# A change to a kernel

A Trainium2 kernel in raw Bass. Each change is traced through the code before it is run; then its result is given, and at the end why.

## The inputs

From the reference program:

~~~python
D_MODEL = 2048
BATCH = 1
SEQ = 256
DEPTH = 1
MLA_HEADS = 8
MLA_Q_RANK = 512
MLA_KV_RANK = 256
MLA_NOPE_DIM = 128
MLA_ROPE_DIM = 64
MLA_QK_DIM = MLA_NOPE_DIM + MLA_ROPE_DIM
MLA_V_DIM = 128
MLA_WIDTH = MLA_HEADS * MLA_V_DIM
ROPE_THETA = 10000.0
Q_BLOCK = 128
NEG_INF = -1e30
GLA_HEADS = 4
GLA_VALUE_DIM = D_MODEL // 2
GLA_KEY_DIM = GLA_VALUE_DIM // 2
GLA_HEAD_K = GLA_KEY_DIM // GLA_HEADS
GLA_HEAD_V = GLA_VALUE_DIM // GLA_HEADS
GLA_GATE_RANK = 16
GLA_GATE_TAU = 16.0
GLA_CHUNK = 64
MIX_WIDTH = MLA_WIDTH + GLA_VALUE_DIM
IN_SPLITS = (MLA_Q_RANK, MLA_KV_RANK, MLA_ROPE_DIM,
             GLA_KEY_DIM, GLA_KEY_DIM, GLA_VALUE_DIM, GLA_GATE_RANK, GLA_VALUE_DIM)
IN_COLS = sum(IN_SPLITS)
D_FF = -(-8 * D_MODEL // (3 * 256)) * 256
N_MOD = 6
RMS_EPS = 1e-6
N_MEM = 256
NSA_HEADS = 16
NSA_GROUPS = 4
NSA_HPG = NSA_HEADS // NSA_GROUPS
HEAD_DIM = 64
NSA_WIDTH = NSA_HEADS * HEAD_DIM
KV_WIDTH = NSA_GROUPS * HEAD_DIM
CMP_LEN = 32
CMP_STRIDE = 16
def setup_inputs(seed=0):
    out = dict(first_inputs(seed))
    for name, value in second_inputs(seed + 1).items():
        if name != "x":
            out[name + "_2"] = value
    return out
def setup_inputs(seed=0):
    import zlib
    import numpy as np
    out = dict(_drawn_inputs(seed))
    spreads = {}
    factors = {'g_pre_mix': 2.747,
     'g_post_mix': 4.431,
     'g_q': 8.0,
     'g_kv': 7.691,
     'g_gla': 15.135,
     'g_pre_ffn': 4.171,
     'g_post_ffn': 18.768,
     'rel_bias_2': 2.868,
     'ln_mix_pre_2': 4.563,
     'ln_mix_post_2': 4.875,
     'ln_x_pre_2': 5.249,
     'ln_x_post_2': 14.878,
     'ln_mem_2': 3.442,
     'ln_ffn_pre_2': 3.566,
     'ln_ffn_post_2': 17.056,
     'cmp_pe_2': 24.174,
     'pool_scale_2': 5.413}
    for name, (base, spread) in spreads.items():
        noise = np.random.default_rng([zlib.crc32(name.encode()), seed]).standard_normal(out[name].shape)
        drawn = base * np.exp(spread * noise) if base else spread * noise
        out[name] = __import__('jax').numpy.asarray(drawn.astype(out[name].dtype))
    for name, factor in factors.items():
        out[name] = (out[name] * factor).astype(out[name].dtype)
    return out
~~~

## The kernel

This version passes the check below. Parts that the changes do not touch are left out, as marked.

~~~python
from contextlib import ExitStack, contextmanager
import numpy as np
import concourse.bass as bass
from concourse import mybir
F32 = mybir.dt.float32
F32R = mybir.dt.float32r
I32 = mybir.dt.int32
U32 = mybir.dt.uint32
ACT = mybir.ActivationFunctionType
ALU = mybir.AluOpType
AX = mybir.AxisListType
P = 128
SEQ, D, RB = 256, 2048, 2
KT = D // P
EPS = 1e-6
NEG = -1e30
MH, QR, KVR, NOPE, ROPE, VD = 8, 512, 256, 128, 64, 128
# ... lines 18 to 22 left out
Z_CQ, Z_CKV, Z_KR = 0, QR, QR + KVR
Z_QG = Z_KR + ROPE
Z_KG = Z_QG + GKEY
# ... lines 26 to 29 left out
ZCH = [(Z_VG + 640, 400), (Z_QG, GKEY), (Z_KG, GKEY), (Z_VG, 320), (Z_VG + 320, 320), (0, 416), (416, 416), (Z_RG, 512), (Z_RG + 512, 512)]
ZN = len(ZCH)
NH, NG, HD = 16, 4, 64
HPG = NH // NG
KVW = NG * HD
CL, CS, CHID = 32, 16, 128
NCMP = (SEQ - CL) // CS + 1
NCMP0 = (P - CL) // CS + 1
POOLW = (2, 4, 8, 16)
PG, PGW = 4, 256
# ... lines 40 to 43 left out
Z2W = Z2_M + 2 * D
Z2N = 8
Z2_PARTS = [(0, Z2_M // Z2N), (Z2_M, 2 * D // Z2N)]
# ... lines 47 to 53 left out
def unit(u):
    i, par, r = u // 4, (u % 4) // 2, u % 2
    return 8 * (i // 4) + 4 * par + i % 4, i, par, r
# ... lines 57 to 99 left out
class Slabs:
    def __init__(self):
        self.raw = self.lin = 0
# ... lines 103 to 105 left out
    def loop(self, i, count, praw, plin, i0=0):
        assert praw % 4 == 0 and plin % 2 == 0
        r, n = self.raw, self.lin
        self.i, self.i0, self.praw, self.plin = i, i0, praw, plin
        yield
        assert self.raw == r + praw and self.lin == n + plin, (self.raw - r, self.lin - n)
        self.i = None
        self.praw = self.plin = 0
        self.raw += praw * (count - 1)
# ... lines 115 to 117 left out
    def raws(self, ahead=0):
        return self.plus(self.raw + ahead, self.praw)
    def lins(self, ahead=0):
        return self.plus(self.lin + ahead, self.plin)
    def landed(self):
        return self.plus(16 * (self.raw // 4 + 1), 4 * self.praw)
    def next(self, linear=True):
        self.raw += 1
        self.lin += linear
# ... lines 127 to 152 left out
def build(nc, A, out):
    ctx = ExitStack()
    with ctx:
        named = {}
        def S(name):
            if name not in named:
                named[name] = ctx.enter_context(nc.semaphore(name))
            return named[name]
# ... lines 161 to 167 left out
        raw = sb("raw", [P, 4, 2048])
        wh = sb("wh", [P, 2, 2048], F32R)
        wl = sb("wl", [P, 2, 2048], F32R)
        X = sb("X", [P, RB, D])
# ... lines 172 to 187 left out
        cT = sb("cT", [P, KT])
# ... lines 189 to 201 left out
        ROWB = at("ROWB", [P, RB, D], zb)
        MEM = at("MEM", [P, RB, D], xt0)
# ... lines 204 to 206 left out
        JUNK = at("JUNK", [P, D], zb + 4 * 8192)
# ... lines 208 to 210 left out
        ACC = at("ACC", [P, D], zb + 4 * 13408)
# ... lines 212 to 215 left out
        G = at("G", [P, D], misc)
        XN = at("XN", [P, RB, D], xt1)
# ... lines 218 to 282 left out
        assert base[0] <= nc.sbuf_usable_end, (base[0], nc.sbuf_usable_end)
        def NSPROB(k):
            return Z2[:, k, Z2_KV:Z2_KV + 512] if k < 2 else nprob[:, k - 2, :]
        def QT(i, par, r):
            c0 = 256 * (i % 4) + P * r
            return Z2[HD * par:HD * par + HD, i // 4, c0:c0 + P]
        def KT2(g, n):
            return Z2[HD * (g % 2):HD * (g % 2) + HD, g // 2, Z2_KV + 512:Z2_KV + 1536].rearrange("p (b c) -> p b c", b=2)[:, :, 0:n]
        def band(g):
            return Z2[:, g // 2, 3 * P * (g % 2):3 * P * (g % 2) + 3 * P]
        def TMPP(g):
            return Z2[:, g % 2, Z2_KV:Z2_KV + 512]
        xqT = at("xqT", [P, XH, SEQ], xt0)
        xp = at("xp", [P, 2, 512], xt0 + 4 * 1024)
        xpT = at("xpT", [P, 2, 512], xt0 + 4 * 2048)
        rel_d = nc.dram_tensor("rel_scratch", [NH, P, REL_W], F32, kind="Internal").ap()
        def kview(w, rows):
            return w.rearrange("(t p) n -> p t n", p=P)
        W = {k: kview(A[k], None) for k in (
            "w_ada", "w_in", "w_uq", "w_uk", "w_uv", "w_out", "w_ffn_gate", "w_ffn_up", "w_ffn_down", "w_in_2",
            "w_br_attn_2", "w_br_pool_2", "w_mix_out_2", "w_xq_2", "w_xkv_2", "w_xo_2", "w_gate_2", "w_up_2",
            "w_down_2")}
        wpool = A["w_pool_2"].rearrange("g (t p) n -> p g t n", p=P)
        block = ctx.enter_context(nc.Block())
        slab_done, hi_made, slab_used, chunk_out = S("slab_done"), S("hi_made"), S("slab_used"), S("chunk_out")
        landed = [S(f"slab_landed{k}") for k in range(4)]
        @block.sync
        def _(sp):
            st = Slabs()
            def slab(src, parts, linear=True):
                r = st.raw
                if r >= 4:
                    sp.wait_ge(slab_done, st.raws(-3))
                n = int(np.prod(parts))
                dst = raw[:, r % 4, 0:n]
                if len(parts) == 2:
                    dst = dst.rearrange("p (t n) -> p t n", t=parts[0])
                if len(parts) == 3:
                    dst = dst.rearrange("p (g t n) -> p g t n", g=parts[0], t=parts[1])
                sp.dma_start(dst, src).then_inc(landed[r % 4], 16)
                st.next(linear)
            def ada(v, k):
                slab(W["w_ada"][:, k, v * D:(v + 1) * D], (D,), False)
            def cols(w, s, c0, width):
                slab(W[w][:, 4 * s:4 * s + 4, c0:c0 + width], (4, width))
            def load(name, dst, src, **how):
                sp.dma_start(dst, src, **how).then_inc(S(name), 16)
            load("con_in", CON[:, :], A["const"])
            load("pos_in", posi[:, :], A["positions"].rearrange("(r p) -> p r", p=P), allow_slow_non_contiguous=True)
            load("mem_in", MEM[:, :, :], A["mem_2"].rearrange("(r p) n -> p r n", p=P))
            at_row = 0
            for name, n in (("g_pre_mix", 16), ("g_pre_ffn", 16), ("ln_mix_pre_2", 16), ("ln_x_pre_2", 16),
                            ("ln_mem_2", 16), ("ln_ffn_pre_2", 16), ("c", 16), ("g_q", 4), ("g_kv", 2),
                            ("pool_scale_2", 8)):
                load("vec_in", VROW[at_row:at_row + n, :], A[name].rearrange("(t p) -> t p", p=P))
                at_row += n
            load("vec_in", BROW[0:96, :], A["b_ada"].rearrange("(t p) -> t p", p=P))
            load("vec_in", BROW[96:112, :], A["g_post_mix"].rearrange("(t p) -> t p", p=P))
            load("vec_in", BROW[112:128, :], A["g_post_ffn"].rearrange("(t p) -> t p", p=P))
# ... lines 342 to 356 stand in the diff
                for c in range(ZK):
# ... lines 358 to 369 stand in the diff
                    load("gla_in", wgu[0:GR, :], A["w_gate_up"])
                    load("gla_in", wgu[GR:GR + 1, :], A["b_gate"].rearrange("(a n) -> a n", a=1))
                    load("gla_in", ggla[:, :], A["g_gla"].partition_broadcast(P))
            for n in range(ZR):
                cols("w_in", n % 4, *ZCH[ZK + n // 4])
                if n in ADA_SHIFT:
                    ada(2, ADA_SHIFT.index(n))
                if n in ADA_NEXT:
                    ada(3, ADA_NEXT.index(n))
            for c in range(3):
                cols("w_uq", 0, 512 * c, 512)
                ada(3, 4 + c)
            slab(W["w_uk"], (2, 1024))
            ada(3, 7)
            slab(W["w_uv"], (2, 1024))
            for k in range(8, KT):
                ada(3, k)
            for c in range(4):
                for s in range(4):
                    cols("w_out", s, 512 * c, 512)
                    ada(4, 4 * c + s)
            def ffn(gate, up, down, extra):
                def ada_row(q):
                    if extra and st.i is not None and st.praw == 16:
                        slab(W["w_ada"][:, bass.ds(st.i * 4 + q, 1), 5 * D:6 * D], (1, D), False)
                def part(w, j):
                    for s in range(4):
                        src = bass.ds(j * 512, 512) if st.i is not None else slice(j * 512, j * 512 + 512)
                        slab(W[w][:, 4 * s:4 * s + 4, src], (4, 512))
                def part_down(j):
                    for n in range(4):
                        src = bass.ds(j * 4, 4) if st.i is not None else slice(j * 4, j * 4 + 4)
                        slab(W[down][:, src, 512 * n:512 * n + 512], (4, 512))
                        if n % 2:
                            ada_row(2 + n // 2)
                part(gate, 0)
                part(up, 0)
                for first, last, per in ((0, FN_ADA, 16), (FN_ADA, FN - 1, 12)) if extra else ((0, FN - 1, 12),):
                    with sp.Fori(first, last) as i, st.loop(i, last - first, per, 12, first):
                        part(gate, i + 1)
                        ada_row(0)
                        part(up, i + 1)
                        ada_row(1)
                        part_down(i)
                part_down(FN - 1)
            ffn("w_ffn_gate", "w_ffn_up", "w_ffn_down", True)
            def z2_cols(first, count, c0, width):
                with sp.Fori(first, first + count) as i, st.loop(i, count, 8, 8, first):
                    for c in range(2):
                        for s in range(4):
                            slab(W["w_in_2"][:, 4 * s:4 * s + 4, bass.ds(i * (2 * width) + (c0 + c * width), width)], (4, width))
            z2_cols(0, 2, *Z2_PARTS[0])
            sp.wait_ge(S("x_added"), added("y1"))
            for k in range(2):
                load("cmp_in", w2s[:, k, :], A["cmp_w2_2"][k])
                load("cmp_in", perow[CS * k:CS * k + CS, :].rearrange("l (h d) -> l h d", h=2),
                     A["cmp_pe_2"][k].rearrange("(h l) d -> l h d", h=2))
            for k in range(2):
# ... lines 428 to 430 left out
            sp.wait_ge(S("rel_out"), 16)
# ... lines 432 to 434 left out
            slab(wpool, (4, 2, 256))
            cols("w_br_attn_2", 0, 0, 512)
            sp.wait_ge(S("n_scored"), UNITS)
# ... lines 438 to 444 left out
            sp.wait_ge(S("turned"), TURN0["att"] + TURN_N["att"])
# ... lines 446 to 451 left out
            sp.wait_ge(S("x_added"), added("mix"))
# ... lines 453 to 456 left out
            sp.wait_ge(S("x_added"), added("xo"))
            load("gain_in", G[:, :], A["ln_ffn_post_2"].partition_broadcast(P))
            rows = out.rearrange("(r p) n -> p r n", p=P)
            for c in range(4):
                sp.wait_ge(S("x_added"), added("y2", c))
                load("stored", rows[:, :, 512 * c:512 * c + 512], X[:, :, 512 * c:512 * c + 512])
            sp.wait_ge(S("stored"), 16 * 4)
        @block.scalar
        def _(act):
# ... lines 466 to 468 left out
            def hi(width=2048):
                act.wait_ge(landed[st.raw % 4], st.landed())
                if st.lin >= 2:
                    act.wait_ge(slab_used, st.lins(-1))
                act.activation(wh[:, st.lin % 2, 0:width], raw[:, st.raw % 4, 0:width], ACT.Copy).then_inc(hi_made, 1)
                st.next()
            def skip(n=1):
                for _ in range(n):
                    st.next(False)
# ... lines 478 to 494 left out
            def post_root(name):
                j = NORMS.index(name)
                act.wait_ge(S("squared"), RB * j + RB)
                f(nstat[:, j, 1, :], nstat[:, j, 0, :], ACT.Sqrt, "rooted", scale=1.0 / D, bias=eps[:, 0:1])
# ... lines 499 to 530 left out
            f(cT[:, :], vT[:, V_C:V_C + 16], ACT.Silu, "c_gated")
# ... lines 532 to 535 left out
            norm_stats("x", lambda r: X[:, r, :], D)
# ... lines 537 to 543 left out
            norm_stats("mem", lambda r: MEM[:, r, :], D)
# ... lines 545 to 554 left out
            def z_evac(c, done):
                c0, width = ZCH[c]
                act.wait_ge(slab_used, done)
                for r in range(RB):
                    act.activation(Z[:, r, c0:c0 + width], PB[z_banks(c)[r]][:, 0:width], ACT.Silu if c0 >= Z_RG else ACT.Copy)\
# ... lines 560 to 622 left out
            def latent(name):
                c0, n = {"cq": (Z_CQ, QR), "ckv": (Z_CKV, KVR)}[name]
                return lambda r: Z[:, r, c0:c0 + n]
# ... lines 626 to 684 left out
            for h in range(MH + 2):
# ... lines 686 to 692 left out
                if 0 <= g < MH:
                    act.wait_ge(S("maxed"), RB * (g + 1))
                    for r in range(RB):
                        part = prob[:, g % 2, P * r:P * (2 * r + 1)]
                        f(part, part, ACT.Exp, "exped", bias=mst[:, g % 4, 0, r:r + 1], accum_out=mst[:, g % 4, 1, r:r + 1])
# ... lines 698 to 726 left out
            def ffn(k, pre, after, more, gain=None):
                if k == 0:
                    norm_stats(pre, lambda r: X[:, r, :], D, after)
                    norm_rows(pre, lambda r: X[:, r, :], lambda r: ROWB[:, r, :])
                turn_hi(pre, XTh, gain=gain, between=hi)
                if k:
                    norm_stats(pre, lambda r: X[:, r, :], D, after)
# ... lines 734 to 777 left out
            norm_stats("z2", lambda r: X[:, r, :], D, "y1")
# ... lines 779 to 791 left out
            def z2_evac(n):
                part, k = n // Z2N, n % Z2N
                c0, width = Z2_PARTS[part]
                for r in range(RB):
                    act.wait_ge(S("first_row"), n - 3) if r == 0 else act.wait_ge(slab_used, first + 4 * (n - 3))
                    act.activation(Z2[:, r, c0 + width * k:c0 + width * k + width], PB[r][:, 0:width], ACT.Copy,
# ... lines 798 to 815 left out
            def merge_gate(c0, n):
                act.wait_ge(chunk_out, RB * (CHUNK0["zin2"] + Z2N + (c0 + n) // 512))
                for r in range(RB):
                    part = Z2[:, r, Z2_M + c0:Z2_M + c0 + n]
                    f(part, part, ACT.Sigmoid, "merge_gated")
            for m in range(STEPS):
# ... lines 822 to 837 left out
                if m == STEP_K:
                    act.wait_ge(S("nk_turned"), 2)
                    for p in range(2):
                        for b in range(2):
                            c0 = Z2_KV + 512 * (1 + b)
                            f(Z2[:, p, c0:c0 + SEQ], PB[4 + p][:, SEQ * b:SEQ * b + SEQ], ACT.Copy, "nk_out")
                    for r in range(RB):
                        f(Z2[:, r, Z2_GL:Z2_U], Z2[:, r, Z2_GL:Z2_U], ACT.Sigmoid, "gates_out")
                if m == STEP_CS[-1]:
                    for r in range(RB):
                        act.wait_ge(S("c_shifted"), r + 1)
                        part = pcs[:, r, :, 0:(NCMP0, NCMP)[r]]
                        f(part, part, ACT.Exp, "c_exped")
# ... lines 851 to 882 left out
            norm_stats("xq", lambda r: X[:, r, :], D, "mix")
# ... lines 884 to 914 left out
        def _(pe):
            st = Slabs()
            def turn(name, src, ready, groups=None, after=None):
                ready()
                for b in groups or range(TURN_N[name]):
# ... lines 920 to 922 left out
                    elif g >= 2:
# ... lines 924 to 940 left out
            def slab_mm(banks, kts, width, first, last, lhs=None, half=False, row_free=None):
                hi_t, lo_t = lhs or (XTh, XTl)
                pe.wait_ge(slab_done, st.raws(1))
# ... lines 944 to 948 left out
                    for q, k in enumerate(kts):
                        rows = slice(P * r, P * r + P)
                        out_ = PB[banks[r]][:, 0:width]
                        pe.matmul(out_, hi_t[:, k, rows], w[0][:, q, :], start=first and q == 0, stop=False)
                        pe.matmul(out_, hi_t[:, k, rows], w[1][:, q, :], start=False, stop=False)
                        mm = pe.matmul(out_, lo_t[:, k, rows], w[0][:, q, :], start=False, stop=last and q == n - 1)
                    if half and r == 0:
                        mm.then_inc(S("first_row"), 1)
                mm.then_inc(slab_used, 1)
                st.next()
            def chunk(c, kts, width, skip=(0, 0, 0, 0), free=None, turning=None, ready=None):
                if free is not None:
                    pe.wait_ge(chunk_out, free)
                elif c >= 2:
                    pe.wait_ge(chunk_out, RB * (c - 1))
                n = len(kts) // 4
                def part(s):
                    if ready:
                        ready(s)
                    slab_mm((2 * (c % 2), 2 * (c % 2) + 1), kts[4 * s:4 * s + 4], width, s == 0, s == n - 1)
                    for _ in range(skip[s]):
                        st.next(False)
                if turning:
                    turn_into(*turning[:3], part, *turning[3:])
                else:
                    for s in range(n):
                        part(s)
            ALL = list(range(KT))
            def mod_sum(v):
                pe.wait_ge(slab_done, st.raws())
                pe.wait_ge(S("mod_ready"), v + 6)
                for k in range(KT):
                    mm = pe.matmul(PB[7][:, k:k + 1], ACC[:, P * k:P * k + P], ones[:, 0:1], start=True, stop=True)
                mm.then_inc(S("mod_sum"), 1)
            def gain_rows(banks):
                for b in range(4):
                    if b >= len(banks):
                        pe.wait_ge(S("g_out"), gain_rows.n + b - 1)
                    for k in range(4):
                        mm = pe.matmul(PB[banks[b % len(banks)]][:, P * k:P * k + P],
                                       gT[:, 4 * b + k:4 * b + k + 1].broadcast_to([P, P]), ident, start=True, stop=True)
                    mm.then_inc(S("g_wide"), 1)
                gain_rows.n += 4
            gain_rows.n = 0
            pe.wait_ge(S("con_in"), 16)
            pe.wait_ge(S("vec_in"), 16 * 13)
            pe.transpose(PB[0][:, 0:126], VROW[0:126, :], ident[0:126, 0:126]).then_inc(S("vec_turned"), 1)
            pe.transpose(PB[1][:, 0:P], BROW[:, :], ident).then_inc(S("vec_turned"), 1)
            pe.wait_ge(S("rel_bias_in"), 32)
            pe.transpose(PB[2][0:BUCKETS, 0:NH], rb16[:, :], ident[0:NH, 0:NH]).then_inc(S("rel_turned"), 1)
            pe.wait_ge(S("rel_turned_out"), 1)
            pe.matmul(PB[3][0:NH, 0:SEQ], rbT[:, :], onehot[:, :], start=True, stop=True).then_inc(S("rel_made"), 1)
            turn("mem", lambda r, k: MEM[:, r, P * k:P * k + P], lambda: pe.wait_ge(S("mem_in"), 16))
            turned_ready("mem")
            turn("x", lambda r, k: XN[:, r, P * k:P * k + P], lambda: pe.wait_ge(S("normed"), RB))
            def mod_parts(q):
                pe.wait_ge(slab_done, st.raws())
                for v in range(2):
# ... lines 1007 to 1013 stand in the diff
            def xkv(n):
                c, s = XKV[n]
                slab_mm((6, 7), ALL[4 * s:4 * s + 4], 512, s == 0, s == 3, lhs=(MTh, MTl))
            pe.wait_ge(S("rel_row"), 1)
            pe.wait_ge(S("vec_out"), 2)
            for _ in range(4):
                st.next(False)
            turned_ready("x")
            xkv(0)
            for _ in range(4):
                st.next(False)
            for q in range(4):
                mod_parts(q)
                xkv(2 * q + 1)
                pe.wait_ge(S("x_lo"), 2 * q + 2)
                for c in range(ZK):
                    slab_mm(z_banks(c), ALL[4 * q:4 * q + 4], ZCH[c][1], q == 0, q == 3)
                    if q < 3 and c < 2:
                        st.next(False)
                        st.next(False)
                if q == 1:
                    pe.wait_ge(chunk_out, RB)
                    for b in range(2):
                        for k in range(2):
                            for r in range(RB):
                                h = 2 * b + k
                                mm = pe.transpose(PB[6 + b][:, SEQ * k + P * r:SEQ * k + P * r + P],
                                                  TMP[:, r, XD * h:XD * h + XD], ident)
                        mm.then_inc(S("xk_turned"), 1)
                if q < 3:
                    st.next(False)
                    if q == 1:
                        pe.wait_ge(S("xk_out"), 2)
                    xkv(2 * q + 2)
                    for _ in range(3):
                        st.next(False)
            def a_turn():
                pe.wait_ge(chunk_out, RB * 3)
                for r in range(RB):
                    mm = pe.transpose(PB[6][0:GR, P * r:P * r + P], Z[:, r, Z_AG:Z_RG], ident)
                mm.then_inc(S("a_turned"), 1)
            def gate():
                pe.wait_ge(chunk_out, RB * 5)
                pe.wait_ge(S("gla_in"), 48)
                pe.wait_ge(S("a_out"), 2)
                for r in range(RB):
                    pe.matmul(PB[4 + r][:, :], aT[:, P * r:P * r + P], wgu[:, :], start=True, stop=True).then_inc(S("gate_in"), 1)
            def cumulated():
                pe.wait_ge(S("log_a"), RB)
                for bank, within in ((6, tri), (4, rev)):
                    for r in range(RB):
                        pe.matmul(PB[bank + r][:, :], within, la[:, r, :], start=True, stop=True).then_inc(S("cum"), 1)
            def decayed_whole():
                pe.wait_ge(S("edec_out"), RB)
                for h in range(GH):
                    for r in range(RB):
                        n = NCH * h + 2 * r
                        mm = pe.matmul(PB[4][:, n:n + 2], la[:, r, GK * h:GK * h + GK], tri[:, CH - 1:P:CH], start=True, stop=True)
                mm.then_inc(S("cum"), 1)
            def qk_turn():
# ... lines 1074 to 1076 left out
                for b in range(4):
                    c0 = (Z_QG, Z_KG)[b % 2]
                    for k in range(2):
                        for r in range(RB):
                            h = 2 * (b // 2) + k
                            mm = pe.transpose(PB[QK_BANK[b]][:, SEQ * k + P * r:SEQ * k + P * r + P],
                                              Z[:, r, c0 + GK * h:c0 + GK * h + GK], ident)
# ... lines 1084 to 1123 left out
            for n in range(ZR):
# ... lines 1125 to 1128 left out
                if n in ADA_SHIFT or n in ADA_NEXT:
                    st.next(False)
# ... lines 1131 to 1159 left out
            for c in range(3):
                chunk(CHUNK0["uq"] + c, [0, 1, 2, 3], 512)
                st.next(False)
            pe.wait_ge(S("gla_done"), RB * GH)
            pe.wait_ge(slab_done, st.raws(1))
# ... lines 1165 to 1175 left out
            st.next()
            st.next(False)
            pe.wait_ge(slab_done, st.raws(1))
# ... lines 1179 to 1190 left out
            st.next()
            st.next(False)
# ... lines 1193 to 1199 left out
            for t in range(MH + 3):
# ... lines 1201 to 1228 left out
                if t == MH + 1:
                    for _ in range(7):
                        st.next(False)
# ... lines 1232 to 1252 left out
            def ffn(k, pre):
                b0 = RB * FN * k
                y0 = 8 * (FN + 1) * k
                def gate_up(j):
                    for half in range(2):
# ... lines 1258 to 1268 left out
                        if st.praw == 16:
                            st.next(False)
# ... lines 1271 to 1280 left out
                def down(j):
                    pe.wait_ge(S("hid_lo"), j * 2 + (b0 + 2))
                    for n in range(4):
# ... lines 1284 to 1293 left out
                        if st.praw == 16 and n % 2:
                            st.next(False)
# ... lines 1296 to 1323 left out
            def raw_turn(b):
# ... lines 1325 to 1327 left out
                for k in range(2):
                    for r in range(RB):
                        c0 = Z2_KV + KVW * (b // 2) + HD * (2 * (b % 2) + k)
                        cols = slice(SEQ * k + P * r, SEQ * k + P * r + P)
                        pe.transpose(PB[4 + b][0:HD, cols], Z2[:, r, c0:c0 + HD], ident)
                        mm = pe.matmul(PB[4 + b][HD:2 * HD, cols], Z2[:, r, c0:c0 + HD], ident, start=True, stop=True)
# ... lines 1334 to 1341 left out
            def compressed():
                pe.wait_ge(S("gelued"), 2)
                for par in range(2):
                    mm = pe.matmul(PB[6][HD * par:HD * par + HD, 0:NG // 2 * NCMP].rearrange("p (q n) -> p q n", q=NG // 2),
                                   w2s[:, 0, :], hidT[:, 0, :].rearrange("p (q g n) -> p g q n", g=2, n=NCMP)[:, par, :, :],
# ... lines 1347 to 1363 left out
            def key_turn():
                pe.wait_ge(S("nq_out"), 4)
                pe.wait_ge(chunk_out, RB * (CHUNK0["zin2"] + 6))
                for p in range(2):
                    for b in range(2):
                        for r in range(RB):
                            c0 = Z2_KV + 512 * (1 + b) + P * p
                            mm = pe.transpose(PB[4 + p][:, SEQ * b + P * r:SEQ * b + P * r + P], Z2[:, r, c0:c0 + P], ident)
                    mm.then_inc(S("nk_turned"), 1)
            def scores(u):
                h, i, par, r = unit(u)
# ... lines 1375 to 1379 left out
                pe.matmul(PB[2 + u % 2][:, 0:2 * nk].rearrange("p (b n) -> p b n", b=2), QT(i, par, r), KT2(g, nk),
                          start=True, stop=True).then_inc(S("n_scored"), 1)
            def cmp_scores(r):
                pe.wait_ge(S("nq_out"), 4)
                n_c = (NCMP0, NCMP)[r]
                for u in range(r, UNITS, RB):
                    h, i, par, _ = unit(u)
                    c0 = 16 * (8 * r + i)
                    mm = pe.matmul(PB[7 - par][:, c0:c0 + n_c], QT(i, par, r), kcT[HD * par:HD * par + HD, h // HPG // 2, 0:n_c],
# ... lines 1389 to 1410 left out
            def weighted(u):
                h, i, par, r = unit(u)
# ... lines 1413 to 1419 left out
                for b in range(2):
                    for k in range(r + 1):
                        c0 = Z2_KV + KVW * (3 + 2 * b) + HD * g
                        blk_ = b * (r + 1) + k
                        pe.matmul(PB[7][:, HD * b:HD * b + HD], pT[:, u % 2, P * blk_:P * blk_ + P],
                                  Z2[:, k, c0:c0 + HD], start=k == 0, stop=k == r)
                pe.matmul(PB[7][:, 2 * HD:3 * HD], pcT[:, 2 * r + h // 8, :], vcb[:, h // 8, h % 8, :], start=True, stop=True)\
                    .then_inc(S("n_pv"), 1)
            def pool_mix(g):
# ... lines 1429 to 1431 left out
                elif g == 2:
# ... lines 1433 to 1435 left out
                for t in range(2):
                    c0 = Z2_U + PGW * g + P * t
                    bank = PB[POOL_BANK[g]]
                    pe.matmul(bank[:, SEQ * t:SEQ * t + SEQ], Z2[:, 0, c0:c0 + P], band(g)[:, 0:SEQ], start=True, stop=False,
                              skip_group_check=True)
                    pe.matmul(bank[:, SEQ * t + P:SEQ * t + SEQ], Z2[:, 1, c0:c0 + P], band(g)[:, SEQ:], start=False,
# ... lines 1442 to 1474 left out
            pe.wait_ge(slab_done, st.raws(1))
# ... lines 1476 to 1485 left out
            st.next()
# ... lines 1487 to 1543 left out
        def _(dve):
# ... lines 1545 to 1548 left out
            def lo(width=2048):
                dve.wait_ge(hi_made, st.lins(1))
                tt(wl[:, st.lin % 2, 0:width], raw[:, st.raw % 4, 0:width], f32(wh[:, st.lin % 2, 0:width]),
                   ALU.subtract).then_inc(slab_done, 1)
                st.next()
            def ada(k, k0=None):
                dve.wait_ge(landed[st.raw % 4], st.landed())
                if st.raw or st.i is not None:
                    dve.wait_ge(slab_done, st.raws())
                w = raw[:, st.raw % 4, :]
                if k0 is not None:
                    ins = dve.scalar_tensor_tensor(ACC[:, :], w, cT[:, bass.ds(k0 + k, 1)], ACC[:, :], ALU.mult, ALU.add)
                elif k == 0:
                    ins = dve.tensor_scalar(ACC[:, :], w, cT[:, 0:1], None, ALU.mult)
                else:
                    ins = dve.scalar_tensor_tensor(ACC[:, :], w, cT[:, k:k + 1], ACC[:, :], ALU.mult, ALU.add)
                ins.then_inc(slab_done, 1)
                st.next(False)
            def mod_fin(v):
# ... lines 1568 to 1571 left out
                elif v == 4:
# ... lines 1573 to 1616 left out
                        if b:
                            rest(b - 1)
                        if between and b in (4, 6, 8):
                            between()
                else:
                    for b in range(n):
                        rest(b) if gain is None else gained_rest(b)
                        if between and b in (3, 5, 7):
                            between()
            def norm_row2(name):
                j = NORMS.index(name)
                norm_inv(name)
                dve.wait_ge(S("rooted_inv"), j + 1)
                dst = XN if name == "x" else ROWB
                dve.tensor_scalar(dst[:, 1, :], X[:, 1, :], nstat[:, j, 2, 1:2], None, ALU.mult).then_inc(S("normed"), 1)
            def weigh(name, c):
                m = 4 * RB * POST.index(name) + RB * c
                for r in range(RB):
                    dve.wait_ge(S("part_sq"), m + r + 1)
                    y = ROWB[:, r, 512 * c:512 * c + 512]
                    tt(y, y, G[:, 512 * c:512 * c + 512], ALU.mult).then_inc(S("weighed"), 1)
            def add_normed(name):
                j, q = NORMS.index(name), POST.index(name)
                dve.wait_ge(S("part_sq"), 4 * RB * (q + 1))
                dve.tensor_reduce(nstat[:, j, 0, :], psq[:, q, :, :], AX.X, ALU.add).then_inc(S("squared"), RB)
                weigh(name, 3)
                norm_inv(name)
                dve.wait_ge(S("rooted_inv"), j + 1)
                dve.wait_ge(S("weighed"), 4 * RB * (q + 1))
                for c in range(4):
                    for r in range(RB):
                        x, y = (t[:, r, 512 * c:512 * c + 512] for t in (X, ROWB))
                        dve.scalar_tensor_tensor(x, y, nstat[:, j, 2, r:r + 1], x, ALU.mult, ALU.add).then_inc(S("x_added"), 1)
            dve.memset(eps[:, :], EPS).then_inc(S("zeroed"), 1)
            dve.memset(one[:, :], 1.0).then_inc(S("zeroed"), 1)
            dve.wait_ge(S("con_in"), 16)
            dve.wait_ge(S("pos_in"), 16)
            link(dve.tensor_copy(posf[:, :], posi[:, :]))
            a, t, m = (ropes[:, k, :, :, :] for k in range(3))
            for r in range(RB):
                for k in range(2):
                    link(dve.tensor_scalar(a[:, r, k, :], invf, posf[:, r:r + 1], None, ALU.mult))
            for k in range(2):
                link(dve.tensor_scalar(t[:, :, k, :], a[:, :, k, :], 1.0 / (2.0 * np.pi), 0.25 if k == 0 else 0.0, ALU.mult, ALU.add))
            link(dve.tensor_scalar(m, t, MAGIC, None, ALU.add))
            link(dve.tensor_scalar(t, m, -MAGIC, None, ALU.add))
            for q, part in enumerate(TWO_PI_PARTS):
                src, dst = ((a, m), (m, a), (a, m))[q]
                link(dve.scalar_tensor_tensor(dst, t, -part, src, ALU.mult, ALU.add))
            link(dve.tensor_scalar(m[:, :, 0, :], m[:, :, 0, :], np.pi / 2, None, ALU.add))
            dve.tensor_scalar(ang[:, :, :, :], m, 3.1415925, -3.1415925, ALU.min, ALU.max).then_inc(S("angle"), 1)
            for k in range(2):
                dve.wait_ge(S("vec_turned"), k + 1)
                n = (126, P)[k]
                dve.tensor_copy((vT, bT)[k][:, 0:n], PB[k][:, 0:n]).then_inc(S("vec_out"), 1)
            dve.wait_ge(S("rel_turned"), 1)
            dve.tensor_copy(rbT[:, :], PB[2][0:BUCKETS, 0:NH]).then_inc(S("rel_turned_out"), 1)
            dve.wait_ge(S("rel_made"), 1)
# ... lines 1675 to 1701 stand in the diff
                dve.wait_ge(S("mod_sum"), 2 * q + 2)
                tt(modA[:, 0, cols], mod_at(q)[:, 0:4], bT[:, cols], ALU.add).then_inc(S("mod_ready"), 1)
                link(tt(mtmp[:, cols], mod_at(q)[:, 4:8], bT[:, KT + 4 * q:KT + 4 * q + 4], ALU.add))
                dve.scalar_tensor_tensor(modA[:, 1, cols], mtmp[:, cols], 1.0, vT[:, V_PRE_MIX + 4 * q:V_PRE_MIX + 4 * q + 4],
                                         ALU.add, ALU.mult).then_inc(S("mod_ready"), 1)
            def h_gained(q):
                dve.wait_ge(S("turn_free"), TURN0["x"] + TURN_N["x"])
                dve.wait_ge(S("mod_ready"), 2 * q + 2)
                for b in (2 * q, 2 * q + 1):
                    for kt in (2 * b, 2 * b + 1):
                        ins = dve.tensor_scalar(XG[:, kt, :], XS[:, kt, :], modA[:, 1, kt:kt + 1], modA[:, 0, kt:kt + 1],
                                                ALU.mult, ALU.add)
                    ins.then_inc(S("gained"), 1)
            def h_lo(q):
                for b in (2 * q, 2 * q + 1):
                    dve.wait_ge(S("gained"), b + 1)
                    dve.wait_ge(S("turn_hi"), HI0["x"] + b + 1)
                    part = slice(2 * b, 2 * b + 2)
# ... lines 1720 to 1731 stand in the diff
                mod_part(q)
                h_gained(q)
                h_lo(q)
                for c in range(ZK):
# ... lines 1736 to 1747 stand in the diff
                dve.tensor_copy(aT[0:GR, :], PB[6][0:GR, 0:SEQ]).then_inc(S("a_out"), 2)
            def log_a():
                for r in range(RB):
                    dve.wait_ge(S("log1p"), r + 1)
                    dve.scalar_tensor_tensor(la[:, r, :], PB[4 + r][:, :], 0.0, kd[:, r, :], ALU.min, ALU.subtract)\
                        .then_inc(S("log_a"), 1)
            def q_decayed():
                dve.wait_ge(S("einv_out"), RB)
                for r in range(RB):
                    q = Z[:, r, Z_QG:Z_KG]
                    dve.scalar_tensor_tensor(q, q, GK ** -0.5, eb[:, r, :], ALU.mult, ALU.mult).then_inc(S("decayed"), 1)
            def k_decayed():
                for r in range(RB):
                    k = Z[:, r, Z_KG:Z_VG]
                    dve.wait_ge(S("edec_out"), r + 1)
                    tt(kd[:, r, :], k, kd[:, r, :], ALU.mult).then_inc(S("k_decayed"), 1)
                    dve.wait_ge(S("k_decayed"), r + 1)
                    tt(k, k, einv[:, r, :], ALU.mult).then_inc(S("decayed"), 1)
            def masked():
                for b in range(2):
                    dve.wait_ge(S("gla_scored"), b + 1)
                    for k in range(2):
                        for r in range(RB):
                            ins = dve.copy_predicated(attT[:, 2 * b + k, r, :], tri.bitcast(U32),
                                                      PB[6 + b][:, SEQ * k + P * r:SEQ * k + P * r + P])
                    ins.then_inc(S("att_masked"), 1)
            def state_steps(pair):
                dve.wait_ge(S("state_add"), pair + 1)
                for m in range(6 * pair, 6 * pair + 6):
                    h, n = m // 3, m % 3
                    bank, half = state_at(h, n)
                    src = PB[bank][:, GV * half:GV * half + GV]
                    if n == 0:
                        dve.tensor_copy(states[:, h, 0, :], src).then_inc(S("stated"), 1)
                    else:
                        dve.wait_ge(S("stated"), m)
                        dve.scalar_tensor_tensor(states[:, h, n, :], states[:, h, n - 1, :], decay[:, h, n:n + 1], src,
                                                 ALU.mult, ALU.add).then_inc(S("stated"), 1)
            for n in range(ZR):
                lo(4 * ZCH[ZK + n // 4][1])
                if n == 2:
                    a_out()
                if n == 5:
                    log_a()
                if n == 7:
                    q_decayed()
                if n == 8:
                    k_decayed()
                if n == 9:
                    link(dve.memset(attT[:, :, :, :], 0.0))
                if n == 11:
                    masked()
                if n == 13:
                    state_steps(0)
                if n == 15:
                    state_steps(1)
                if n == 20:
                    norm_inv("cq")
# ... lines 1806 to 1875 left out
            def ada_lo():
                ada(next(scale_f))
# ... lines 1878 to 1888 left out
            def ffn(k, pre, gain, shift, more):
# ... lines 1890 to 1930 left out
                if k == 0:
                    link(dve.memset(ACC[:, :], 0.0))
# ... lines 1933 to 1989 left out
            def biased(u):
                h, i, par, r = unit(u)
# ... lines 1992 to 2008 left out
            def cmp_shifted():
# ... lines 2010 to 2012 left out
                for r in range(RB):
                    n = (NCMP0, NCMP)[r]
                    c0 = (P - 1 + CL, CL - 1)[r]
                    part, top = pcs[:, r, :, 0:n], cst[:, 0, r, :]
                    for par in range(2):
                        def heads(ap):
                            return ap.rearrange("p (a q b) c -> p a q b c", q=2, b=4)[:, :, par, :, :]
                        link(tt(heads(part), PB[7 - par][:, P * r:P * r + P].rearrange("p (a b c) -> p a b c", a=2, b=4)[:, :, :, 0:n],
                                heads(REL[:, :, c0:c0 + CS * (n - 1) + 1:CS]), ALU.add))
                    link(dve.tensor_reduce(top, part, AX.X, ALU.max))
                    link(dve.tensor_scalar(top, top, -1e29, None, ALU.max))
                    tt(part, part, top.unsqueeze(2).broadcast_to([P, NH, n]), ALU.subtract).then_inc(S("c_shifted"), 1)
# ... lines 2025 to 2031 left out
            def cmp_weighed():
                dve.wait_ge(S("gates_out"), RB)
                dve.wait_ge(S("c_exped"), RB)
                for r in range(RB):
                    part, den, wt = pcs[:, r, :, 0:(NCMP0, NCMP)[r]], cst[:, 1, r, :], cst[:, 2, r, :]
                    link(dve.tensor_reduce(den, part, AX.X, ALU.add))
# ... lines 2038 to 2040 left out
                    tt(part, part, wt.unsqueeze(2).broadcast_to([P, NH, (NCMP0, NCMP)[r]]), ALU.mult).then_inc(S("c_prob"), 1)
            def gathered(u):
                h, i, par, r = unit(u)
# ... lines 2044 to 2099 left out
            def merge(c):
# ... lines 2101 to 2103 left out
                for r in range(RB):
                    ga, gp = (Z2[:, r, Z2_M + D * k + 512 * c:Z2_M + D * k + 512 * c + 512] for k in range(2))
# ... lines 2106 to 2150 left out
def kernel(**inputs):
# ... lines 2152 to 2156 left out
    drop = ("w_ada", "b_ada", "g_pre_mix", "g_post_mix", "w_in", "g_q", "w_uq", "g_kv", "w_uk", "w_uv", "w_gate_up", "b_gate",
# ... lines 2158 to 2162 left out
    A = {name: nc.dram_tensor(f"in_{name}", a.shape, mybir.dt.from_np(a.dtype), kind="ExternalInput").ap()
         for name, a in host.items()}
    out = nc.dram_tensor("out_x", (SEQ, D), F32, kind="ExternalOutput").ap()
    build(nc, A, out)
    r = run_bass_kernel_spmd(nc, [{f"in_{name}": a for name, a in host.items()}], core_ids=[0])
    return r.results[0]["out_x"].reshape(1, SEQ, D)
~~~

## The check

Each version is built for the chip and then run in the instruction-level simulator with its race detector on. The run must end, and the outputs must be finite and agree with the reference within bounds. A version can fail by a data race, a semaphore race, a deadlock, NaN or inf, wrong values, a read of memory that it has not written, or a refusal by the build. The simulator fills memory that was never written with NaN and refuses most reads of bytes that still belong to an earlier tile. The race detector takes semaphore waits and drains, with what follows from them, as order. Queue order serves between TensorE's matmuls and transposes, except in the row-tile case below; on another engine it does not order a compute instruction's write after an earlier compute instruction's read, whatever the distance. It also counts as data races, when nothing orders them, two engines on one PSUM bank and 32-partition quadrant, reads included; two matmuls from different row tiles of one tiling mode into one bank and quadrant; and two Pool instructions in which different Q7 cores both read or both write the same 16 partitions, the cores being counted from each operand's start partition. A wait on an engine's compute instruction covers its earlier compute instructions. Most reads of SBUF or PSUM bytes last written under another tensor's name are refused, padding included.

## Change 1, to the kernel above

~~~diff
--- before.py
+++ after.py
@@ -342,15 +342,21 @@
             load("rel_bias_in", rb16[:, :], A["rel_bias_2"])
             load("rel_bias_in", onehot[:, :], A["onehot"])
             load("x_in", X[:, :, :], A["x"].rearrange("(r p) n -> p r n", p=P))
-            def ada_part(v, q, s):
-                slab(W["w_ada"][:, 4 * s:4 * s + 4, v * D + 512 * q:v * D + 512 * q + 512], (4, 512), False)
+            def ada_part(q, s):
+                r = st.raw
+                if r >= 4:
+                    sp.wait_ge(slab_done, st.raws(-3))
+                for t in range(2):
+                    both = W["w_ada"][:, 2 * s + t, 0:2 * D].rearrange("p (v n) -> p v n", v=2)[:, :, 512 * q:512 * q + 512]
+                    sp.dma_start(raw[:, r % 4, 1024 * t:1024 * t + 1024].rearrange("p (v n) -> p v n", v=2), both)\
+                        .then_inc(landed[r % 4] if t else S(f"half_landed{r % 4}"), 16)
+                st.next(False)
             def xkv(n):
                 c, s = XKV[n]
                 cols("w_xkv_2", s, 512 * c, 512)
-            for v in range(2):
-                for s in range(4):
-                    ada_part(v, 0, s)
-                if v == 0:
+            for s in range(8):
+                ada_part(0, s)
+                if s == 3:
                     xkv(0)
             for q in range(4):
                 xkv(2 * q + 1)
@@ -358,12 +364,12 @@
                     cols("w_in", q, *ZCH[c])
                     if q < 3 and c < 2:
                         for s in range(2 * c, 2 * c + 2):
-                            ada_part(0, q + 1, s)
+                            ada_part(q + 1, s)
                 if q < 3:
-                    ada_part(1, q + 1, 0)
+                    ada_part(q + 1, 4)
                     xkv(2 * q + 2)
-                    for s in range(1, 4):
-                        ada_part(1, q + 1, s)
+                    for s in range(5, 8):
+                        ada_part(q + 1, s)
                 if q == 1:
                     sp.wait_ge(S("rel_row"), 1)
                     sp.wait_ge(S("angle"), 1)
@@ -1007,7 +1013,7 @@
                     for k in range(4):
                         o = mod_at(q)[:, 4 * v + k:4 * v + k + 1]
                         for par in range(2):
-                            c0 = 512 * (2 * v + par) + P * k
+                            c0 = 512 * (2 * par + v) + P * k
                             mm = pe.matmul(o, ACC[:, c0:c0 + P], ones[:, 0:1], start=q == 0 and par == 0, stop=par == 1,
                                            skip_group_check=True)
                     mm.then_inc(S("mod_sum"), 1)
@@ -1675,27 +1681,28 @@
             dve.tensor_copy(relrow[:, 0:SEQ], PB[3][0:NH, 0:SEQ]).then_inc(S("rel_row"), 1)
             dve.memset(relrow[:, SEQ:REL_W], NEG).then_inc(S("rel_row"), 1)
             dve.wait_ge(S("c_gated"), 1)
-            def ada_part(v, q, s):
-                dve.wait_ge(landed[st.raw % 4], st.landed())
-                for t in range(4):
-                    part = ACC[:, 512 * (2 * v + t % 2):512 * (2 * v + t % 2) + 512]
-                    w, c = raw[:, st.raw % 4, 512 * t:512 * t + 512], cT[:, 4 * s + t:4 * s + t + 1]
-                    if s == 0 and t < 2:
+            def ada_part(q, s):
+                slot = st.raw % 4
+                ada_part.halves[slot] += 16
+                for t in range(2):
+                    if t == 0:
+                        dve.wait_ge(S(f"half_landed{slot}"), ada_part.halves[slot])
+                    else:
+                        dve.wait_ge(landed[slot], st.landed())
+                    part = ACC[:, 1024 * t:1024 * t + 1024]
+                    w, c = raw[:, st.raw % 4, 1024 * t:1024 * t + 1024], cT[:, 2 * s + t:2 * s + t + 1]
+                    if s == 0:
                         ins = dve.tensor_scalar(part, w, c, None, ALU.mult)
                     else:
-                        if t == 0:
-                            dve.wait_ge(S("ada_step"), ada_part.n)
-                        elif t == 1:
-                            dve.wait_ge(slab_done, st.raws())
-                        else:
-                            dve.wait_ge(S("ada_step"), ada_part.n - 1)
+                        dve.wait_ge(S("ada_step"), ada_part.n) if t == 0 else dve.wait_ge(slab_done, st.raws())
                         ins = dve.scalar_tensor_tensor(part, w, c, part, ALU.mult, ALU.add)
-                    if t < 3:
+                    if t == 0:
                         ins.then_inc(S("ada_step"), 1)
                         ada_part.n += 1
                     else:
                         ins.then_inc(slab_done, 1)
                 st.next(False)
+            ada_part.halves = [0] * 4
             ada_part.n = 0
             def mod_part(q):
                 cols = slice(4 * q, 4 * q + 4)
@@ -1720,12 +1727,12 @@
                     tt(XTl[:, part, :], XG[:, part, :], f32(XTh[:, part, :]), ALU.subtract).then_inc(S("x_lo"), 1)
             turn_lo("mem", MTh, MTl, gain=vT[:, V_LN_MEM:V_LN_MEM + KT])
             for s in range(4):
-                ada_part(0, 0, s)
+                ada_part(0, s)
                 if s == 1:
                     norm_row2("x")
             lo()
-            for s in range(4):
-                ada_part(1, 0, s)
+            for s in range(4, 8):
+                ada_part(0, s)
             norm_inv("mem")
             for q in range(4):
                 lo()
@@ -1736,12 +1743,12 @@
                     lo(4 * ZCH[c][1])
                     if q < 3 and c < 2:
                         for s in range(2 * c, 2 * c + 2):
-                            ada_part(0, q + 1, s)
+                            ada_part(q + 1, s)
                 if q < 3:
-                    ada_part(1, q + 1, 0)
+                    ada_part(q + 1, 4)
                     lo()
-                    for s in range(1, 4):
-                        ada_part(1, q + 1, s)
+                    for s in range(5, 8):
+                        ada_part(q + 1, s)
             def a_out():
                 link(dve.memset(aT[:, :], 1.0))
                 dve.wait_ge(S("a_turned"), 1)
~~~

### Trace

**1. The hunks, in order.**
- SP `ada_part(q, s)`: issues two DMAs into one `raw` slot (columns 0:1024 and 1024:2048). They increment the new `half_landed{slot}` for t=0 and `landed[slot]` for t=1.
- SP prologue: eight ada slabs for q=0, with `xkv(0)` after s=3.
- SP loop: indices 2c and 2c+1 (c<2), then 4, `xkv`, 5..7, for q+1.
- PE `mod_parts`: `c0` goes from `512*(2*v+par)` to `512*(2*par+v)` in `ACC`.
- DVE `ada_part(q, s)`: two 1024-wide operations instead of four 512-wide ones; touches `ada_step`, `slab_done`, `ada_part.halves`.
- DVE prologue and loop: the same renumbering.

**2. Slab order across engines.** SP issues s=0..3, xkv(0), s=4..7, which is raw 0..3, 4, 5..8. DVE does `for s in range(4)`, `lo()`, `for s in range(4, 8)`: equal. PE has four `st.next(False)`, `xkv(0)`, four more: raw is 9 at `mod_parts(0)`. In trip q=0 SP issues xkv(1) at raw 9, then w_in chunks with two ada slabs after c=0 and after c=1, then s=4, xkv(2), s=5..7. PE skips two, two, one, then xkv, then three. Per q that is 2+2+1+3 = 8, all of s=0..7. Trip q=3 has none. The number of slabs per place is the same as before the change, so ACT's skips, in the lines left out, need no new numbers.

**3. Do source and coefficient agree?** For (q, s, t) SP reads `W["w_ada"][:, 2 * s + t, 0:2 * D]`, split as (v n), columns 512q:512q+512. Source is [128, 2, 512]; destination `raw[:, r % 4, 1024*t:...]` rearranged with v=2 is [128, 2, 512]. DVE multiplies that half by `cT[:, 2*s+t]`. s=0 gives rows 0, 1; s=4 gives 8, 9; s=7 gives 14, 15. All 16 rows occur once. The column for v is v·2048+512q, as in the old slice. The last dimension is 512 contiguous floats on both sides, 256 runs per DMA, far from a descriptor limit.

**4. Does PE read the new layout?** `ACC[:, 1024*t:...]` holds the sum over rows of parity t, with v at 512v inside it: address 1024·t+512·v. PE reads `512 * (2 * par + v) + P * k`, the same address with par=t. v=1, par=0, k=3 gives 896..1023: the v=1 block of the even half. The old split was also t%2 with rows ascending, so even the rounding order is kept. `start=q == 0 and par == 0` is untouched: each column's par=1 matmul follows its par=0 at once, so the bit clearing by the next column's start meets only finished columns.

**5. Slot reuse.** Can the t=0 DMA of slab r overwrite slot r%4 too early? SP waits `slab_done` at `st.raws(-3)` = r-3 for r≥4, which means slabs 0..r-4 are consumed. For r=5 (slot 1) that is 2: slab 1's increment sits on its t=1 instruction. Its t=0 read was earlier on DVE, and a wait on the later instruction covers it. The second DMA follows the same wait on SP. The two write disjoint bytes, so their lack of mutual order is harmless.

**6. Counts of the two landing semaphores.** `landed[slot]` still rises 16 per slab: an ada slab contributes only the t=1 DMA, and `st.landed()` = 16·(raw//4+1) holds for DVE and for ACT's `hi`. `half_landed` rises only on ada slabs, hence the list. Raw 0..3 take each slot to 16; raw 5, 6, 7, 8 are slots 1, 2, 3, 0 and take them to 32. DVE adds 16 to `halves[slot]` per call, so its waits are 16 and 32 likewise. Could two DMAs in flight fill one threshold between them? The Trainium skill's page on DMA bandwidth and descriptors warns of exactly that sharing. Here the t=0 and t=1 DMAs have separate semaphores, and the next DMA on either is issued only after `slab_done` from a DVE instruction behind both waits. That closes it.

**7. A w_in slab following an ada slab in a slot.** ACT reads all of `raw` after `landed[slot]` only. Those bytes come from one DMA of that slab, and the older half DMA was finished before DVE consumed it, before SP's `slab_done` wait. No unordered write remains.

**8. DVE accumulator dependencies.** The skill's Vector engine page says the pipeline drain does not make a same-engine read-after-write safe, so each chain needs a wait.
- t=0, s≥1: `ada_step` ≥ `ada_part.n`. At s=1, n=1, and the earlier t=0 incremented it. At s=4, n=4, across the `lo()`. At (q=1, s=1), n=9. Every increment so far is covered.
- t=1, s≥1: `slab_done` ≥ `st.raws()` = all earlier slabs. s=1 waits 1, the increment of slab 0's t=1. s=4 is raw 5 and waits 5, which includes xkv(0)'s `lo`.
- Each increment comes from DVE in order, and none depends on the waiting instruction itself.

**9. s=0 overwrites without a wait.** For q+1 both halves of `ACC` are now overwritten at once, earlier than the old v=1 slab. Is PE still reading them? DVE ran `mod_part(q)` first, which waits `mod_sum` ≥ 2q+2. PE increments that once per v after its last matmul, so both v blocks are read. For q=0 that is 2, before `ada_part(1, 0)`. The write-after-write is ordered through PE's `slab_done` wait at the end of the previous set: raw 9 for q=0, the t=1 of s=7, with t=0 covered as earlier.

**10. First touch of the upper half at q=0.** `ACC` columns 1024:2048 used to be written first after `lo()`; now already at raw 0. `ACC` spans words 13408..15455 from `zb`; `ROWB` ends at 4096 and `JUNK` at 10240, so those two are clear. Other overlays are in lines left out, so nothing can be claimed for them.

**11. After the loop, and deadlock.** The later DVE `ada(0)` writes `ACC` after `mod_part(3)` waited 8: fine. The first DVE wait needs only SP's first DMA, SP needs only DVE progress from four slabs back, and PE waits 9 at `mod_parts(0)`, reached by the eight ada slabs plus one `lo`. No cycle.

**12. Build rules.** The scalar `[P, 1]` and in-place SBUF operands have the same form as before, 1024 wide. `ada_part.halves` is set before the first call, and DVE's slot is a plain integer there. Four more semaphores are created; the total is in omitted lines.

**13. Weighing.** No printed line yields a fault. The riskiest new access is the s=0 overwrite of both halves of `ACC`, closed by `dve.wait_ge(S("mod_sum"), 2 * q + 2)`. Next is the t=0 read on its own semaphore, closed by `halves` and SP's `slab_done` wait. The remaining risk is an unseen overlay of the upper half of `ACC`. The forecast is a pass.

Verdict before the run: it passes the check (chance of passing: 87 in 100).

### Result

The version passed the check. It also gave the right result on a Trainium2 chip.

## Why change 1 passed

A near version failed with a semaphore race:

~~~text
SemaphoreRace: DVE (I-10674) waits for semaphore $114 half_landed >= 16, which can be met by SP (I-170) (incremented it to 16) and also by SP (I-176) (incremented it to 64): on hardware the wait may pass after either.
~~~

From that version to this one:

~~~diff
--- before.py
+++ after.py
@@ -350,5 +350,5 @@
                     both = W["w_ada"][:, 2 * s + t, 0:2 * D].rearrange("p (v n) -> p v n", v=2)[:, :, 512 * q:512 * q + 512]
                     sp.dma_start(raw[:, r % 4, 1024 * t:1024 * t + 1024].rearrange("p (v n) -> p v n", v=2), both)\
-                        .then_inc(landed[r % 4] if t else S("half_landed"), 16)
+                        .then_inc(landed[r % 4] if t else S(f"half_landed{r % 4}"), 16)
                 st.next(False)
             def xkv(n):
@@ -1683,6 +1683,11 @@
             dve.wait_ge(S("c_gated"), 1)
             def ada_part(q, s):
+                slot = st.raw % 4
+                ada_part.halves[slot] += 16
                 for t in range(2):
-                    dve.wait_ge(S("half_landed"), 16 * (8 * q + s + 1)) if t == 0 else dve.wait_ge(landed[st.raw % 4], st.landed())
+                    if t == 0:
+                        dve.wait_ge(S(f"half_landed{slot}"), ada_part.halves[slot])
+                    else:
+                        dve.wait_ge(landed[slot], st.landed())
                     part = ACC[:, 1024 * t:1024 * t + 1024]
                     w, c = raw[:, st.raw % 4, 1024 * t:1024 * t + 1024], cT[:, 2 * s + t:2 * s + t + 1]
@@ -1698,4 +1703,5 @@
                         ins.then_inc(slab_done, 1)
                 st.next(False)
+            ada_part.halves = [0] * 4
             ada_part.n = 0
             def mod_part(q):
~~~

The easiest place to break is the wait before the t=0 operation. Each `raw` slot now receives two DMAs, and SP fills the first four slots (s=0..3) before any consumer wait. Four half DMAs are therefore in flight together.

In the near version all of them incremented the one `half_landed`. The message shows `half_landed >= 16` satisfied by I-170, which makes 16, or by I-176, which makes 64. I-176 is likely the half DMA of s=3. On the chip, increments from a later DMA can make up the 16 while s=0's data is incomplete. The Trainium skill's DMA page gives this rule: one semaphore per in-flight slot, not one per stream.

Here `.then_inc(landed[r % 4] if t else S(f"half_landed{r % 4}"), 16)` separates the slots, and `ada_part.halves[slot] += 16` counts only the ada slabs in that slot. The next DMA on the same name follows `sp.wait_ge(slab_done, st.raws(-3))`. That count includes every earlier slab of the slot, and an ada slab's t=1 instruction increments it after DVE has passed both landing waits. Raw 0 and raw 8 share slot 0: raw 8 waits for 5, which includes slab 0, so threshold 16 has one possible source.

The trace in hindsight. Step 6 decided it: it raised the question of two DMAs filling one threshold and closed it with separate names, the 16 and 32 counts and the `slab_done` wait. Step 13 put the s=0 overwrite of `ACC` first and the t=0 wait second, though the near run failed at the latter. Step 10 left other overlays of `ACC` to lines left out, step 12 did the same for the semaphore total, and the pass settles both for this build. The order of steps 8 and 9 also held in the checker, and the chip run gave the right result.

To carry over. When a slab load is split into several DMAs with a new landing semaphore, count how many such DMAs the ring lets fly at once; give each slot its own semaphore, and check that its next DMA is ordered after the previous wait on it, or after the increments which that wait counted.
